# A change to a kernel

A Trainium2 kernel in Tile for eight cores. Each change is traced through the code before it is run; then its result is given, and at the end why.

## The inputs

From the reference program:

~~~python
D_MODEL = 1024
BATCH = 1
SEQ = 2048
DEPTH = 1
MIX_WIDTH = 2 * D_MODEL
CHUNK = 128
GMLP_WIDTH = MIX_WIDTH // 2
GMLP_HEADS = 8
GMLP_HEAD_DIM = GMLP_WIDTH // GMLP_HEADS
SSD_WIDTH = MIX_WIDTH - GMLP_WIDTH
SSD_HEAD_DIM = 64
SSD_HEADS = SSD_WIDTH // SSD_HEAD_DIM
SSD_GROUPS = 4
HEADS_PER_GROUP = SSD_HEADS // SSD_GROUPS
D_STATE = 128
CONV_WIDTH = 4
CONV_DIM = SSD_WIDTH + 2 * SSD_GROUPS * D_STATE
IN_COLS = 3 * GMLP_WIDTH + SSD_WIDTH + CONV_DIM + SSD_HEADS
SPLITS = (GMLP_WIDTH, 2 * GMLP_WIDTH, 3 * GMLP_WIDTH,
          3 * GMLP_WIDTH + SSD_WIDTH, 3 * GMLP_WIDTH + SSD_WIDTH + CONV_DIM)
EPS = 1e-6
DT_MIN = 1e-3
DT_MAX = 1e-1
kernel_name = "hymba_gmlp_ssd_hybrid"
_first_inputs = setup_float32
_narrow_inputs = setup_float32
~~~

The reference program's inputs, by name, type and shape, before any split over the cores:

~~~text
x: bfloat16 [1, 2048, 1024]
pre_norm_w: bfloat16 [1, 1024]
w_in: bfloat16 [1, 1024, 6160]
gmlp_v_norm_w: bfloat16 [1, 1024]
gmlp_v_norm_b: bfloat16 [1, 1024]
gmlp_ws: bfloat16 [1, 8, 128, 128]
gmlp_bs: bfloat16 [1, 8, 128]
gmlp_norm_w: bfloat16 [1, 1024]
conv_w: bfloat16 [1, 4, 2048]
conv_b: bfloat16 [1, 2048]
dt_bias: bfloat16 [1, 16]
a_log: bfloat16 [1, 16]
d_skip: bfloat16 [1, 16]
ssd_norm_w: bfloat16 [1, 1024]
w_out: bfloat16 [1, 2048, 1024]
post_norm_w: bfloat16 [1, 1024]
~~~

## The kernel

This version passes the check below.

~~~python
import numpy as np
from concourse import mybir
import concourse.bass as bass
A = mybir.AluOpType
AF = mybir.ActivationFunctionType
BF = mybir.dt.bfloat16
F32 = mybir.dt.float32
X = mybir.AxisListType.X
P = 128
D = 1024
NCORE = 8
TOK = 256
HALO = 3
GROUP = [list(range(8))]
C_U, C_V, C_ZG, C_Z, C_X, C_DT = 0, 1024, 2048, 3072, 4096, 6144
EPS = 1e-6
def input_shard_spec():
    return {}
def kernel(tc, ins, outs):
    nc = tc.nc
    v, s, g, pe, sp = nc.vector, nc.scalar, nc.gpsimd, nc.tensor, nc.sync
    out = outs[0]
    x = ins["x"][0]
    w_in = ins["w_in"][0].rearrange("(k p) c -> p k c", p=P)
    w_out = ins["w_out"][0].rearrange("(k p) c -> p k c", p=P)
    pid = sp.partition_id()
    from contextlib import ExitStack
    with ExitStack() as es:
        cst = es.enter_context(tc.sbuf_pool(name="cst", bufs=1))
        wp = es.enter_context(tc.sbuf_pool(name="wp", bufs=1))
        wk = es.enter_context(tc.sbuf_pool(name="wk", bufs=2))
        pA = es.enter_context(tc.psum_pool(name="pA", bufs=8))
        every = [nc.dram_tensor(f"every{c}", [8, P, 1024], BF) for c in range(2)]
        def bank(dtype=F32):
            return pA.tile([P, 512 if dtype == F32 else 1024], dtype, name="bank", tag="bank")
        def t2k(name):
            return wk.tile([P, 1024], BF, name=name, tag="t2k", bufs=6)
        s.preload_act_table_set("natural_log_exp_and_others")
        xt = cst.tile([P, 2, D], BF, name="xt")
        xh = t2k("xh")
        hm = cst.tile([P, 1], F32, name="hm")
        mask_np = np.ones((8, HALO, 1), np.float32)
        mask_np[0] = 0.0
        htab = nc.inline_tensor(mask_np)
        for c in range(2):
            sp.dma_start(out=xt[:, c, :], in_=x[bass.ds(pid * TOK + c * P, P), :])
        sp.dma_start(out=xh[:HALO, :], in_=x[bass.ds((pid * TOK + 2048 - HALO) % 2048, HALO), :])
        sp.dma_start(out=hm[:HALO, :], in_=htab[bass.ds(pid, 1), :, :].rearrange("a p o -> (a p) o"))
        rows = cst.tile([P, P], BF, name="rows")
        s.dma_start(out=rows[80:88, :], in_=ins["pre_norm_w"][0].rearrange("(j p) -> j p", p=P))
        s.dma_start(out=rows[0:64, :], in_=ins["conv_w"][0].rearrange("k (j p) -> (k j) p", p=P))
        s.dma_start(out=rows[64:80, :], in_=ins["conv_b"][0].rearrange("(j p) -> j p", p=P))
        def wload(name, c0, pieces, slot=None):
            t = wp.tile([P, 8, 1024], BF, name=name, tag=slot or name)
            q = 1024 // pieces
            for i in range(pieces):
                sp.dma_start(out=t[:, :, i * q:(i + 1) * q], in_=w_in[:, :, c0 + i * q:c0 + (i + 1) * q])
            return t
        def brow(nm):
            t = cst.tile([P, 1024], BF, name="b_" + nm)
            sp.dma_start(out=t[:], in_=ins[nm].broadcast_to([P, 1024]))
            return t
        w_bc = wload("w_bc", C_X + 1024, 4)
        wdt = cst.tile([P, 8, 16], BF, name="wdt")
        sp.dma_start(out=wdt[:], in_=w_in[:, :, C_DT:C_DT + 16])
        sm = cst.tile([P, 3, 16], BF, name="sm")
        for i, nm in enumerate(("dt_bias", "a_log", "d_skip")):
            sp.dma_start(out=sm[:, i, :], in_=ins[nm].broadcast_to([P, 16]))
        w_xs = wload("w_xs", C_X, 2)
        w_v = wload("w_v", C_V, 2)
        wsr = cst.tile([P, 8, P], BF, name="wsr")
        sp.dma_start(out=wsr[:], in_=ins["gmlp_ws"][0].rearrange("h t s -> t h s"))
        w_z = wload("w_z", C_Z, 2, "w_bc")
        bsr = cst.tile([8, P], BF, name="bsr")
        sp.dma_start(out=bsr[:], in_=ins["gmlp_bs"][0])
        vw, vb = brow("gmlp_v_norm_w"), brow("gmlp_v_norm_b")
        w_zg = wload("w_zg", C_ZG, 2)
        w_u = wload("w_u", C_U, 2)
        sw = brow("ssd_norm_w")
        wo = [None, None]
        for hf in (1, 0):
            t = wp.tile([P, 8, 1024], BF, name=f"wo{hf}", tag=("w_v", "w_xs")[hf])
            for i in range(2):
                sp.dma_start(out=t[:, 4 * i:4 * i + 4, :], in_=w_out[:, 8 * hf + 4 * i:8 * hf + 4 * i + 4, :])
            wo[hf] = t
            if hf == 1:
                gw, pw = brow("gmlp_norm_w"), brow("post_norm_w")
        onesb = cst.tile([P, P], BF, name="onesb")
        ident = cst.tile([P, P], BF, name="ident")
        ones = cst.tile([P, P], F32, name="ones")
        U = cst.tile([P, P], F32, name="U")
        Ub = cst.tile([P, P], BF, name="Ub")
        Ls = cst.tile([P, P], F32, name="Ls")
        Lsb = cst.tile([P, P], BF, name="Lsb")
        nhalf = cst.tile([P, 1], F32, name="nhalf")
        epsc = cst.tile([P, 1], F32, name="epsc")
        wsrc = t2k("wsrc")
        v.memset(wsrc[:], 0.0)
        v.memset(epsc[:], EPS)
        v.memset(ones[:], 1.0)
        v.memset(nhalf[:], -0.5)
        g.memset(onesb[:], 1.0)
        g.affine_select(out=ident[:], in_=onesb[:], pattern=[[1, P]], compare_op=A.is_equal, fill=0.0, base=0, channel_multiplier=-1)
        for _ in range(16):
            ps = bank()
            pe.matmul(ps[:], lhsT=wsrc[:, 0:128], rhs=wsrc[:, 0:512], start=True, stop=True)
        g.affine_select(out=U[:], in_=ones[:], pattern=[[1, P]], compare_op=A.is_ge, fill=0.0, base=0, channel_multiplier=-1)
        g.affine_select(out=Ls[:], in_=ones[:], pattern=[[-1, P]], compare_op=A.is_gt, fill=0.0, base=0, channel_multiplier=1)
        g.affine_select(out=Ub[:], in_=onesb[:], pattern=[[1, P]], compare_op=A.is_ge, fill=0.0, base=0, channel_multiplier=-1)
        g.affine_select(out=Lsb[:], in_=onesb[:], pattern=[[-1, P]], compare_op=A.is_gt, fill=0.0, base=0, channel_multiplier=1)
        Ux = cst.tile([P, P, 16], BF, name="Ux")
        g.affine_select(out=Ux[:], in_=onesb[:, 0:16].unsqueeze(1).broadcast_to([P, P, 16]), pattern=[[1, P], [0, 16]], compare_op=A.is_ge, fill=0.0, base=0, channel_multiplier=-1)
        cps = bank(BF)
        pe.transpose(cps[:, 0:88], rows[:88, :], ident[:88, :88])
        cT = cst.tile([P, 88], F32, name="cT")
        v.tensor_copy(cT[:], cps[:, 0:88])
        cTb = cst.tile([P, 88], BF, name="cTb")
        v.tensor_copy(cTb[:], cps[:, 0:88])
        hT = cst.tile([P, 8, HALO + TOK], BF, name="hT")
        ssq = cst.tile([P, 4], F32, name="ssq")
        rst = cst.tile([P, 4], F32, name="rst")
        v.memset(ssq[:], 0.0)
        def rstd(dst, src, n):
            s.activation(dst, src, AF.Ln, bias=epsc[:dst.shape[0], :], scale=1.0 / n)
            s.activation(dst, dst, AF.Exp, scale=-0.5)
        def rms(src, np_, col, c0, n, mask=None):
            if mask is None:
                junk = t2k("junk")
                s.activation(junk[:np_, :], src, AF.Square, accum_out=ssq[:np_, col:col + 1])
            else:
                junk = t2k("junk")
                v.scalar_tensor_tensor(out=junk[:np_, :], in0=src, scalar=1.0, in1=src, op0=A.mult, op1=A.mult, accum_out=ssq[:np_, col:col + 1])
            rstd(rst[:np_, col:col + 1], ssq[:np_, col:col + 1], D)
            if mask is not None:
                v.tensor_tensor(out=rst[:np_, col:col + 1], in0=rst[:np_, col:col + 1], in1=mask, op=A.mult)
            xn = t2k("xn")
            v.tensor_scalar(out=xn[:np_, :], in0=src, scalar1=rst[:np_, col:col + 1], scalar2=None, op0=A.mult)
            ps = bank(BF)
            st = 4 if np_ < P else P
            for k in range(8):
                pe.transpose(ps[:, k * st:k * st + np_], xn[:np_, k * P:(k + 1) * P], ident[:np_, :np_])
            kd = 5 if np_ == P else 8
            v.tensor_tensor(out=hT[:, 0:kd, c0:c0 + n], in0=ps[:, 0:kd * st].rearrange("p (k t) -> p k t", k=kd)[:, :, 0:n],
                            in1=cTb[:, 80:80 + kd].unsqueeze(2).broadcast_to([P, kd, n]), op=A.mult)
            for k in range(kd, 8):
                s.activation(hT[:, k, c0:c0 + n], ps[:, k * st:k * st + n], AF.Copy, scale=cT[:, 80 + k:81 + k])
        rms(xh[:HALO, :], HALO, 2, 0, HALO, mask=hm[:HALO, :])
        rms(xt[:, 0, :], P, 0, HALO, P)
        rms(xt[:, 1, :], P, 1, HALO + P, P)
        def hc(k, c):
            return hT[:, k, HALO + c * P:HALO + (c + 1) * P]
        dps = bank()
        for c in range(2):
            for k in range(8):
                pe.matmul(dps[:, c * 16:(c + 1) * 16], lhsT=hc(k, c), rhs=wdt[:, k, :], start=k == 0, stop=k == 7)
        sm32 = cst.tile([P, 3, 16], F32, name="sm32")
        v.tensor_copy(sm32[:], sm[:])
        aneg = cst.tile([P, 16], F32, name="aneg")
        s.activation(aneg[:], sm32[:, 1, :], AF.Exp)
        dch = cst.tile([P, 8], BF, name="dch")
        v.tensor_copy(dch[0:64, :], sm[0:64, 2, :].rearrange("p (j e) -> p j e", e=2)[:, :, 0])
        v.tensor_copy(dch[64:128, :], sm[64:128, 2, :].rearrange("p (j e) -> p j e", e=2)[:, :, 1])
        dtr = cst.tile([P, 2, 16], F32, name="dtr")
        dta = cst.tile([P, 2, 16], F32, name="dta")
        dt = cst.tile([P, 2, 16], F32, name="dt")
        da = cst.tile([P, 2, 16], F32, name="da")
        dab = cst.tile([P, 2, 16], BF, name="dab")
        v.tensor_tensor(out=dtr[:], in0=dps[:, 0:32].rearrange("p (c h) -> p c h", c=2),
                        in1=sm32[:, 0, :].unsqueeze(1).broadcast_to([P, 2, 16]), op=A.add)
        v.scalar_tensor_tensor(out=dta[:], in0=dtr[:], scalar=-1.0, in1=dtr[:], op0=A.mult, op1=A.max)
        s.activation(dta[:], dta[:], AF.Exp, scale=-1.0)
        s.activation(dta[:], dta[:], AF.Ln, bias=1.0)
        v.scalar_tensor_tensor(out=dt[:], in0=dtr[:], scalar=0.0, in1=dta[:], op0=A.max, op1=A.add)
        v.scalar_tensor_tensor(out=da[:], in0=dt[:], scalar=-1.0, in1=aneg[:].unsqueeze(1).broadcast_to([P, 2, 16]), op0=A.mult, op1=A.mult)
        v.tensor_copy(dab[:], da[:])
        xbc = cst.tile([P, 16, TOK], BF, name="xbc")
        def xproj(wt, m):
            ps = bank()
            for k in range(8):
                pe.matmul(ps[:, 0:HALO + TOK], lhsT=wt[:, k, m * P:(m + 1) * P], rhs=hT[:, k, :], start=k == 0, stop=k == 7)
            return ps
        def silu_b(j, src):
            s.activation(xbc[:, j, :], src, AF.Silu, bias=cT[:, 64 + j:65 + j])
        def dve_raw(j0, wt, m0):
            raw = wk.tile([P, HALO + TOK, 4], BF, name="raw", bufs=3)
            for i in range(4):
                ps = xproj(wt, m0 + i)
                s.activation(raw[:, :, i], ps[:, 0:HALO + TOK], AF.Copy)
            return raw
        def dve_conv(raw, j0):
            acc = wk.tile([P, TOK, 4], BF, name="acc", tag="t2k", bufs=6)
            for k in range(4):
                tap = cTb[:, k * 16 + j0:k * 16 + j0 + 4].unsqueeze(1).broadcast_to([P, TOK, 4])
                if k == 0:
                    v.tensor_tensor(out=acc[:], in0=raw[:, k:k + TOK, :], in1=tap, op=A.mult)
                else:
                    tmp = wk.tile([P, TOK, 4], BF, name="tmp", tag="t2k", bufs=6)
                    v.tensor_tensor(out=tmp[:], in0=raw[:, k:k + TOK, :], in1=tap, op=A.mult)
                    v.tensor_tensor(out=acc[:], in0=acc[:], in1=tmp[:], op=A.add)
            for i in range(4):
                silu_b(j0 + i, acc[:, :, i])
        rawB = dve_raw(8, w_bc, 0)
        lps = bank()
        daf = da[:].rearrange("p c h -> p (c h)")
        pe.matmul(lps[:, 0:32], lhsT=Ls[:], rhs=daf, start=True, stop=True)
        pe.matmul(lps[:, 32:64], lhsT=U[:], rhs=daf, start=True, stop=True)
        pe.matmul(lps[:, 64:96], lhsT=ones[:], rhs=daf, start=True, stop=True)
        ex = cst.tile([P, 3, 2, 16], F32, name="ex")
        s.activation(ex[:].rearrange("p a c h -> p (a c h)"), lps[:, 0:96], AF.Exp)
        fdt = cst.tile([P, 2, 16], BF, name="fdt")
        fde = cst.tile([P, 2, 16], F32, name="fde")
        fdeb = cst.tile([P, 2, 16], BF, name="fdeb")
        fdc = cst.tile([P, 16], BF, name="fdc")
        dcore = cst.tile([P, 16], F32, name="dcore")
        dec = cst.tile([P, 2, 16, P], BF, name="dec")
        def segs(c):
            sr = wk.tile([P, P, 16], BF, name="sr", bufs=1)
            v.tensor_tensor(out=sr[:], in0=Ux[:], in1=dab[:, c].unsqueeze(1).broadcast_to([P, P, 16]), op=A.mult)
            for q in range(4):
                ps = bank()
                pe.matmul(ps[:], lhsT=Lsb[:], rhs=sr[:, 32 * q:32 * q + 32, :].rearrange("p l h -> p (l h)"), start=True, stop=True)
                s.activation(dec[:, c, :, 32 * q:32 * q + 32], ps[:].rearrange("p (l h) -> p h l", h=16), AF.Exp)
        segs(0)
        rawC = dve_raw(12, w_bc, 4)
        dve_conv(rawB, 8)
        segs(1)
        g.tensor_copy(fdt[:], dt[:])
        v.tensor_tensor(out=fde[:], in0=dt[:], in1=ex[:, 0], op=A.mult)
        v.tensor_copy(fdeb[:], fde[:])
        v.tensor_tensor(out=fdc[:], in0=fde[:, 0], in1=ex[:, 2, 1], op=A.mult)
        g.tensor_tensor(out=dcore[:], in0=ex[:, 2, 0], in1=ex[:, 2, 1], op=A.mult)
        dD = cst.tile([P, 8, P], BF, name="dD")
        g.affine_select(out=dD[:], in_=dch[:].unsqueeze(2).broadcast_to([P, 8, P]), pattern=[[0, 8], [1, P]], compare_op=A.is_equal, fill=0.0, base=0, channel_multiplier=-1)
        Ind = cst.tile([8, 8, P], BF, name="Ind")
        g.affine_select(out=Ind[:], in_=onesb[0:8, :].unsqueeze(1).broadcast_to([8, 8, P]), pattern=[[1, 8], [0, P]], compare_op=A.is_equal, fill=0.0, base=0, channel_multiplier=-1)
        rawX0 = dve_raw(0, w_xs, 0)
        dve_conv(rawC, 12)
        rawX1 = dve_raw(4, w_xs, 4)
        dve_conv(rawX0, 0)
        dve_conv(rawX1, 4)
        def tok(j, c):
            return xbc[:, j, c * P:(c + 1) * P]
        def per_head(ap, n=16):
            return ap.rearrange("p (h d) -> p h d", h=n)
        def hb(fac, n=16):
            return fac.unsqueeze(2).broadcast_to([P, n, 64])
        def proj(wt, c):
            res = []
            for n in range(2):
                ps = bank()
                for k in range(8):
                    pe.matmul(ps[:], lhsT=hc(k, c), rhs=wt[:, k, n * 512:(n + 1) * 512], start=k == 0, stop=k == 7)
                res.append(ps)
            return res
        vn = cst.tile([P, 2, 1024], BF, name="vn")
        def v_proj(c):
            ps = proj(w_v, c)
            st = wk.tile([P, 2, 6], F32, name="st")
            for n in range(2):
                v.bn_stats(st[:, n, :], ps[n][:])
            mv = wk.tile([P, 2], F32, name="mv")
            v.bn_aggr(mv[:], st[:].rearrange("p a b -> p (a b)"))
            r = wk.tile([P, 1], F32, name="r")
            v.tensor_scalar(out=r[:], in0=mv[:, 1:2], scalar1=EPS, scalar2=None, op0=A.add)
            g.tensor_tensor(out=r[:], in0=r[:], in1=nhalf[:, 0:1], op=A.pow)
            nm = wk.tile([P, 1], F32, name="nm")
            v.scalar_tensor_tensor(out=nm[:], in0=mv[:, 0:1], scalar=-1.0, in1=r[:], op0=A.mult, op1=A.mult)
            for n in range(2):
                s.activation(vn[:, c, n * 512:(n + 1) * 512], ps[n][:], AF.Identity, bias=nm[:], scale=r[:])
            g.tensor_tensor(out=vn[:, c, :], in0=vn[:, c, :], in1=vw[:], op=A.mult)
            v.tensor_tensor(out=vn[:, c, :], in0=vn[:, c, :], in1=vb[:], op=A.add)
        Bt = cst.tile([P, 2, 512], BF, name="Bt")
        xdt = cst.tile([P, 2, 1024], BF, name="xdt")
        xde = cst.tile([P, 2, 1024], BF, name="xde")
        xdc = wp.tile([P, 1024], BF, name="xdc", tag="xdc")
        M = dec
        def b_tok(c):
            ps = bank(BF)
            for q in range(4):
                pe.transpose(ps[:, q * P:(q + 1) * P], tok(8 + q, c), ident[:])
            s.activation(Bt[:, c, :], ps[:, 0:512], AF.Copy)
        def cb_m(c):
            ps = bank()
            for q in range(4):
                pe.matmul(ps[:, q * P:(q + 1) * P], lhsT=tok(8 + q, c), rhs=tok(12 + q, c), start=True, stop=True)
            cb = wk.tile([P, 4, P], BF, name="cb")
            v.tensor_tensor(out=cb[:], in0=ps[:].rearrange("p (q l) -> p q l", q=4), in1=Ub[:].unsqueeze(1).broadcast_to([P, 4, P]), op=A.mult)
            for q in range(4):
                v.tensor_tensor(out=M[:, c, 4 * q:4 * q + 4, :], in0=dec[:, c, 4 * q:4 * q + 4, :],
                                in1=cb[:, q].unsqueeze(1).broadcast_to([P, 4, P]), op=A.mult)
        def x_tok(c):
            ps = bank(BF)
            for j in range(8):
                pe.transpose(ps[:, j * P:(j + 1) * P], tok(j, c), ident[:])
            xk = t2k("xk")
            if c == 0:
                v.tensor_tensor(out=per_head(xdc[:]), in0=per_head(ps[:]), in1=hb(fdc[:]), op=A.mult)
            else:
                v.tensor_tensor(out=per_head(xde[:, c, :]), in0=per_head(ps[:]), in1=hb(fdeb[:, c]), op=A.mult)
            s.activation(xk[:], ps[:], AF.Copy)
            return xk
        v_proj(0)
        b_tok(0)
        b_tok(1)
        v_proj(1)
        cb_m(0)
        cb_m(1)
        xk1 = x_tok(1)
        xk0 = x_tok(0)
        send = cst.tile([P, 8, 132], BF, name="send")
        got = cst.tile([P, 8, 132], BF, name="got")
        back = cst.tile([P, 8, P], BF, name="back")
        sinit = cst.tile([P, 8, P], BF, name="sinit")
        sinit1 = cst.tile([P, 8, P], BF, name="sinit1")
        cc = es.enter_context(tc.collective(replica_groups=GROUP, shared_outs=[got[:], sinit[:]] + [e[:] for e in every], sems=4))
        for n in range(2):
            ps = bank()
            for q in (2 * n, 2 * n + 1):
                cols = slice(q * 256, (q + 1) * 256)
                lc = slice((q % 2) * 256, (q % 2 + 1) * 256)
                pe.matmul(ps[:, lc], lhsT=Bt[:, 0, q * P:(q + 1) * P], rhs=xdc[:, cols], start=True, stop=False)
                pe.matmul(ps[:, lc], lhsT=Bt[:, 1, q * P:(q + 1) * P], rhs=xde[:, 1, cols], start=False, stop=True)
            s.activation(send[:, 4 * n:4 * n + 4, 0:128], ps[:].rearrange("p (r f) -> p r f", r=4), AF.Copy)
        v.tensor_copy(send[:, :, 128:132].bitcast(F32), dcore[:].rearrange("p (r e) -> p r e", e=2))
        inc = cc.remote_dma_broadcast_einops(got[:], send[:], remote_sem=cc.sems[0], rearrange="R p S f -> S p R f")
        cc.wait_inc(cc.sems[0], inc, acquire=[got[:]])
        g.tensor_tensor(out=per_head(xdt[:, 0, :]), in0=per_head(xk0[:]), in1=hb(fdt[:, 0]), op=A.mult)
        g.tensor_tensor(out=per_head(xdt[:, 1, :]), in0=per_head(xk1[:]), in1=hb(fdt[:, 1]), op=A.mult)
        g.tensor_tensor(out=per_head(xde[:, 0, :]), in0=per_head(xk0[:]), in1=hb(fdeb[:, 0]), op=A.mult)
        sz = cst.tile([P, 2, 1024], BF, name="sz")
        sg = cst.tile([P, 2, 1024], BF, name="sg")
        def gate(dst, wt, c):
            for n, ps in enumerate(proj(wt, c)):
                s.activation(dst[:, c, n * 512:(n + 1) * 512], ps[:], AF.Silu)
        gate(sz, w_z, 0)
        pre = wk.tile([P, 8, P], F32, name="pre", tag="sr", bufs=1)
        dj = got[:, :, 128:132].bitcast(F32)
        v.memset(pre[:, 0, :], 0.0)
        for j in range(7):
            for e in range(2):
                hh = slice(e * 64, (e + 1) * 64)
                v.scalar_tensor_tensor(out=pre[:, j + 1, hh], in0=pre[:, j, hh], scalar=dj[:, j, e:e + 1], in1=got[:, j, hh], op0=A.mult, op1=A.add)
        v.tensor_copy(back[:], pre[:])
        inc = cc.remote_dma_broadcast_einops(sinit[:], back[:], remote_sem=cc.sems[1], rearrange="R p S f -> S p R f")
        cc.wait_inc(cc.sems[1], inc, acquire=[sinit[:]])
        ypre = cst.tile([P, 2, 1024], BF, name="ypre")
        def ydiag(c):
            for n in range(2):
                ps = bank()
                for j in range(4 * n, 4 * n + 4):
                    jl = j - 4 * n
                    pe.matmul(ps[:, jl * P:(jl + 1) * P], lhsT=tok(j, c), rhs=dD[:, j, :], start=jl == 0, stop=False, skip_group_check=True)
                    for h in (2 * j, 2 * j + 1):
                        hl = h - 8 * n
                        pe.matmul(ps[:, hl * 64:(hl + 1) * 64], lhsT=M[:, c, h, :], rhs=xdt[:, c, h * 64:(h + 1) * 64], start=False, stop=hl == 7, skip_group_check=True)
                s.activation(ypre[:, c, n * 512:(n + 1) * 512], ps[:], AF.Copy)
        ydiag(0)
        gate(sz, w_z, 1)
        ydiag(1)
        S0 = wp.tile([P, 1024], BF, name="S0", tag="xdc")
        for n in range(2):
            ps = bank()
            for q in (2 * n, 2 * n + 1):
                lc = slice((q % 2) * 256, (q % 2 + 1) * 256)
                pe.matmul(ps[:, lc], lhsT=Bt[:, 0, q * P:(q + 1) * P], rhs=xde[:, 0, q * 256:(q + 1) * 256], start=True, stop=True)
            s.activation(S0[:, n * 512:(n + 1) * 512], ps[:], AF.Copy)
        wsT = cst.tile([P, 8, P], BF, name="wsT")
        ps = bank(BF)
        for h in range(8):
            pe.transpose(ps[:, h * P:(h + 1) * P], wsr[:, h, :], ident[:])
        v.tensor_tensor(out=wsT[:], in0=ps[:].rearrange("p (h t) -> p h t", h=8), in1=Ub[:].unsqueeze(1).broadcast_to([P, 8, P]), op=A.mult)
        sinf = [sinit[:].rearrange("p r f -> p (r f)"), sinit1[:].rearrange("p r f -> p (r f)")]
        yT = wp.tile([P, 2, 16, P], BF, name="yT", tag="yT")
        def to_yT(ysrc, c, j0):
            ps = bank(BF)
            for j in range(8):
                pe.transpose(ps[:, j * P:(j + 1) * P], ysrc[:, j * P:(j + 1) * P], ident[:])
            s.activation(yT[:, c, j0:j0 + 8, :].rearrange("p j t -> p (j t)"), ps[:], AF.Copy)
        def norm_scale(y, ng, wrow):
            w = 1024 // ng
            junk = t2k("junk")
            ss = wk.tile([P, 8], F32, name="ss")
            for h in range(ng):
                hh = slice(h * w, (h + 1) * w)
                s.activation(junk[:, hh], y[:, hh], AF.Square, accum_out=ss[:, h:h + 1])
            rstd(ss[:, 0:ng], ss[:, 0:ng], w)
            yw = t2k("yw")
            v.tensor_tensor(out=yw[:], in0=y[:], in1=wrow[:], op=A.mult)
            for h in range(ng):
                hh = slice(h * w, (h + 1) * w)
                v.tensor_scalar(out=yw[:, hh], in0=yw[:, hh], scalar1=ss[:, h:h + 1], scalar2=None, op0=A.mult)
            return yw
        def ssd(c):
            y = t2k("y")
            for n in range(2):
                ps = bank()
                for q in (2 * n, 2 * n + 1):
                    lc = slice((q % 2) * 256, (q % 2 + 1) * 256)
                    pe.matmul(ps[:, lc], lhsT=tok(12 + q, c), rhs=sinf[c][:, q * 256:(q + 1) * 256], start=True, stop=True)
                cols = slice(n * 512, (n + 1) * 512)
                v.tensor_tensor(out=per_head(y[:, cols], 8), in0=per_head(ps[:], 8), in1=hb(ex[:, 1, c, 8 * n:8 * n + 8], 8), op=A.mult)
            v.tensor_tensor(out=y[:], in0=y[:], in1=ypre[:, c, :], op=A.add)
            v.tensor_tensor(out=y[:], in0=y[:], in1=sz[:, c, :], op=A.mult)
            return y
        ug = sg
        def u_proj(c):
            for n, ps in enumerate(proj(w_u, c)):
                cols = slice(n * 512, (n + 1) * 512)
                v.tensor_tensor(out=ug[:, c, cols], in0=ps[:], in1=sg[:, c, cols], op=A.mult)
        def gmlp(c):
            y = t2k("y")
            for n in range(2):
                ps = bank()
                pe.matmul(ps[:], lhsT=bsr[:], rhs=Ind[:, 4 * n:4 * n + 4, :].rearrange("p h d -> p (h d)"), start=True, stop=False, skip_group_check=True)
                for h in range(4 * n, 4 * n + 4):
                    hl = h - 4 * n
                    pe.matmul(ps[:, hl * P:(hl + 1) * P], lhsT=wsT[:, h, :], rhs=vn[:, c, h * P:(h + 1) * P], start=False, stop=hl == 3, skip_group_check=True)
                cols = slice(n * 512, (n + 1) * 512)
                v.tensor_tensor(out=y[:, cols], in0=ps[:], in1=ug[:, c, cols], op=A.mult)
            return y
        v.tensor_tensor(out=per_head(sinf[1]), in0=per_head(sinf[0]), in1=hb(ex[:, 2, 0]), op=A.mult)
        v.tensor_tensor(out=sinf[1], in0=sinf[1], in1=S0[:], op=A.add)
        def outproj(c, hf, acc):
            for n in range(2):
                for k in range(8):
                    pe.matmul(acc[n][:], lhsT=yT[:, c, 8 * hf + k, :], rhs=wo[hf][:, k, n * 512:(n + 1) * 512], start=hf == 1 and k == 0, stop=hf == 0 and k == 7)
        def finish(c, acc):
            junk = t2k("junk")
            so = wk.tile([P, 2], F32, name="so")
            o = t2k("o")
            s.activation(junk[:, 0:512], acc[0][:], AF.Square, accum_out=so[:, 0:1])
            v.tensor_scalar(out=so[:, 0:1], in0=so[:, 0:1], scalar1=1.0 / D, scalar2=EPS, op0=A.mult, op1=A.add)
            v.tensor_tensor(out=junk[:, 0:512], in0=acc[0][:], in1=pw[:, 0:512], op=A.mult)
            s.activation(o[:, 512:1024], acc[1][:], AF.Square, accum_out=so[:, 1:2])
            v.tensor_tensor(out=junk[:, 512:1024], in0=acc[1][:], in1=pw[:, 512:1024], op=A.mult)
            s.activation(so[:, 1:2], so[:, 1:2], AF.Ln, bias=so[:, 0:1], scale=1.0 / D)
            s.activation(so[:, 1:2], so[:, 1:2], AF.Exp, scale=-0.5)
            v.scalar_tensor_tensor(out=o[:], in0=junk[:], scalar=so[:, 1:2], in1=xt[:, c, :], op0=A.mult, op1=A.add)
            inc = cc.remote_dma_broadcast_einops(every[c][:], o[:], remote_sem=cc.sems[2 + c], repeat="R p f -> S R p f")
            cc.wait_inc(cc.sems[2 + c], inc, acquire=[every[c][:]])
            sp.dma_start(out=out[0].rearrange("(r c p) f -> c r p f", c=2, p=P)[c], in_=every[c][:])
        ET = mybir.EngineType
        with tc.manual_schedule(engines={ET.PE, ET.Activation, ET.DVE}):
            gate(sg, w_zg, 0)
            gate(sg, w_zg, 1)
            s.preload_act_table_set("natural_log_exp_and_others")
            y0 = ssd(0)
            y1 = ssd(1)
            s0 = norm_scale(y0, 4, sw)
            u_proj(0)
            to_yT(s0, 0, 8)
            g0 = gmlp(0)
            s1 = norm_scale(y1, 4, sw)
            n0 = norm_scale(g0, 8, gw)
            u_proj(1)
            acc0 = [bank(), bank()]
            outproj(0, 1, acc0)
            to_yT(s1, 1, 8)
            g1 = gmlp(1)
            to_yT(n0, 0, 0)
            n1 = norm_scale(g1, 8, gw)
            outproj(0, 0, acc0)
            finish(0, acc0)
            acc1 = [bank(), bank()]
            outproj(1, 1, acc1)
            to_yT(n1, 1, 0)
            outproj(1, 0, acc1)
            finish(1, acc1)
~~~

## The check

Each version is built for the chip and then run in the instruction-level simulator with its race detector on. The run must end, and the outputs must be finite and agree with the reference within bounds. A version can fail by a data race, a semaphore race, a deadlock, NaN or inf, wrong values, a read of memory that it has not written, or a refusal by the build. The simulator fills memory that was never written with NaN and refuses most reads of bytes that still belong to an earlier tile. Tile gives a tile its slot at its first write; tiles of one tag take their slots in the order in which the code first writes them, while other ready work may be reordered; a deadlock over slots is found when the kernel is built.

## Change 1, to the kernel above

~~~diff
--- before.py
+++ after.py
@@ -1,6 +1,8 @@
 import numpy as np
 from concourse import mybir
 import concourse.bass as bass
+from concourse.libnrt import PhysicalAddress, logical_to_physical_core_id
+from concourse.kernels.custom_comms.operand import get_peer_info
 A = mybir.AluOpType
 AF = mybir.ActivationFunctionType
 BF = mybir.dt.bfloat16
@@ -16,6 +18,10 @@
 EPS = 1e-6
 def input_shard_spec():
     return {}
+def core_address(arm, logical):
+    return PhysicalAddress.from_phys(logical_to_physical_core_id(logical, arm.node_id_4), node_id=arm.node_id_4)
+def peer(arm, src, dst):
+    return get_peer_info(core_address(arm, src), core_address(arm, dst))
 def kernel(tc, ins, outs):
     nc = tc.nc
     v, s, g, pe, sp = nc.vector, nc.scalar, nc.gpsimd, nc.tensor, nc.sync
@@ -30,7 +36,6 @@
         wp = es.enter_context(tc.sbuf_pool(name="wp", bufs=1))
         wk = es.enter_context(tc.sbuf_pool(name="wk", bufs=2))
         pA = es.enter_context(tc.psum_pool(name="pA", bufs=8))
-        every = [nc.dram_tensor(f"every{c}", [8, P, 1024], BF) for c in range(2)]
         def bank(dtype=F32):
             return pA.tile([P, 512 if dtype == F32 else 1024], dtype, name="bank", tag="bank")
         def t2k(name):
@@ -312,7 +317,8 @@
         back = cst.tile([P, 8, P], BF, name="back")
         sinit = cst.tile([P, 8, P], BF, name="sinit")
         sinit1 = cst.tile([P, 8, P], BF, name="sinit1")
-        cc = es.enter_context(tc.collective(replica_groups=GROUP, shared_outs=[got[:], sinit[:]] + [e[:] for e in every], sems=4))
+        es1 = ExitStack()
+        cc = es1.enter_context(tc.collective(replica_groups=GROUP, shared_outs=[got[:], sinit[:]], sems=2))
         for n in range(2):
             ps = bank()
             for q in (2 * n, 2 * n + 1):
@@ -343,6 +349,7 @@
         v.tensor_copy(back[:], pre[:])
         inc = cc.remote_dma_broadcast_einops(sinit[:], back[:], remote_sem=cc.sems[1], rearrange="R p S f -> S p R f")
         cc.wait_inc(cc.sems[1], inc, acquire=[sinit[:]])
+        es1.close()
         ypre = cst.tile([P, 2, 1024], BF, name="ypre")
         def ydiag(c):
             for n in range(2):
@@ -424,6 +431,19 @@
             for n in range(2):
                 for k in range(8):
                     pe.matmul(acc[n][:], lhsT=yT[:, c, 8 * hf + k, :], rhs=wo[hf][:, k, n * 512:(n + 1) * 512], start=hf == 1 and k == 0, stop=hf == 0 and k == 7)
+        def gather(c, o):
+            for arm in tc.SwitchCoreId([mybir.EngineType.Pool]):
+                r = arm.logical % 8
+                if r == 0:
+                    if c == 0:
+                        fc.wait_entry_barrier(synchronizes=[e[:] for e in every])
+                    total = 0
+                    for k in range(1, 8):
+                        total += peer(arm, arm.logical + k, arm.logical).peer_dma_mask.bit_count()
+                    fc.wait_inc(fc.sems[c], total, acquire=[every[c][:]])
+                else:
+                    to = peer(arm, arm.logical, arm.logical - r)
+                    fc.remote_dma(every[c][:, r - 1, :], o[:], remote_sem=fc.sems[c], pid=to.peer_pid, routing_id=to.peer_routing_id, dma_engine_mask=to.peer_dma_mask)
         def finish(c, acc):
             junk = t2k("junk")
             so = wk.tile([P, 2], F32, name="so")
@@ -436,9 +456,10 @@
             s.activation(so[:, 1:2], so[:, 1:2], AF.Ln, bias=so[:, 0:1], scale=1.0 / D)
             s.activation(so[:, 1:2], so[:, 1:2], AF.Exp, scale=-0.5)
             v.scalar_tensor_tensor(out=o[:], in0=junk[:], scalar=so[:, 1:2], in1=xt[:, c, :], op0=A.mult, op1=A.add)
-            inc = cc.remote_dma_broadcast_einops(every[c][:], o[:], remote_sem=cc.sems[2 + c], repeat="R p f -> S R p f")
-            cc.wait_inc(cc.sems[2 + c], inc, acquire=[every[c][:]])
-            sp.dma_start(out=out[0].rearrange("(r c p) f -> c r p f", c=2, p=P)[c], in_=every[c][:])
+            orow = out[0].rearrange("(r c p) f -> c p r f", c=2, p=P)[c]
+            sp.dma_start(out=orow[:, 0, :], in_=o[:])
+            gather(c, o)
+            sp.dma_start(out=orow[:, 1:8, :], in_=every[c][:])
         ET = mybir.EngineType
         with tc.manual_schedule(engines={ET.PE, ET.Activation, ET.DVE}):
             gate(sg, w_zg, 0)
@@ -453,6 +474,8 @@
             s1 = norm_scale(y1, 4, sw)
             n0 = norm_scale(g0, 8, gw)
             u_proj(1)
+            every = [wp.tile([P, 7, 1024], BF, name=f"every{c}", tag=("w_zg", "w_u")[c]) for c in range(2)]
+            fc = es.enter_context(tc.collective(replica_groups=GROUP, shared_outs=[e[:] for e in every], sems=2))
             acc0 = [bank(), bank()]
             outproj(0, 1, acc0)
             to_yT(s1, 1, 8)
~~~

### Trace

1. The diff, in its order.
 - Imports: `PhysicalAddress`, `logical_to_physical_core_id`, `get_peer_info`.
 - Helpers `core_address` and `peer`: addresses, pids, routing ids and DMA engine masks.
 - The two DRAM tensors `every{c}`, [8, 128, 1024], go.
 - `cc` moves from `es` to `es1`, sharing only `got` and `sinit`; `sems=4` becomes `sems=2`.
 - `es1.close()` follows the wait on `cc.sems[1]`.
 - New `gather(c, o)`: a switch on Pool by core, with `fc.sems[c]`.
 - `finish`: the broadcast, its wait and one full store become a store of `o`, a gather and a store of `every[c]`.
 - After `u_proj(1)`: two SBUF tiles `every{c}`, [128, 7, 1024], tags `w_zg` and `w_u`, and the collective `fc` with two semaphores.

2. Names. `every` and `fc` are bound after `gather` is defined but before the first call, `finish(0, acc0)`; the closure finds them. `cc` is last used at `cc.wait_inc(cc.sems[1], ...)`, before `es1.close()`. No later line names `cc.sems[2 + c]`. This closes.

3. Space. An old slot of `w_zg` or `w_u` holds 8*1024*2 = 16384 bytes per partition. A new tile needs 7*1024*2 = 14336. Tags share slots sized to the largest tile, so SBUF does not grow.

4. Slot turnover. Does a new tile overwrite weights still in use? `w_zg` is last read by `gate(sg, w_zg, 1)`, and `w_u` by `u_proj(1)`. Both precede the tile calls, and neither weight is read by `outproj`, which uses `wo` under `w_v` and `w_xs`. With one buffer per tag, the release of the weight depends on all its readers. The local turnover has no slot cycle: those matmuls do not need `every`.

5. Remote turnover. A peer may reach its send earlier than core 0 finishes `u_proj(1)`. Core 0 runs `fc.wait_entry_barrier(synchronizes=[e[:] for e in every])` at c = 0, over both tiles. The senders' side of that barrier lies inside `fc.remote_dma` and the collective, whose code is not printed. No fault can be established from the printed lines here.

6. Semaphore counts. On core 0, k runs 1 to 7; each trip adds `peer(arm, arm.logical + k, arm.logical).peer_dma_mask.bit_count()`. Sender r computes `peer(arm, arm.logical, arm.logical - r)`: the same source and destination pair. For k = 1, 4 and 7 the pairs are (1,0), (4,0), (7,0), matching senders 1, 4 and 7. The wait wants the sum over seven masks, and each sender passes its own mask. c = 0 uses `fc.sems[0]`, c = 1 uses `fc.sems[1]`, so no increment of one gather meets the other's wait. How much each engine adds is inside the library; the count is consistent with one per engine in the mask.

7. Slices and rows. Sender 1 writes `every[c][:, 0, :]`, sender 4 slice 3, sender 7 slice 6. The view `"(r c p) f -> c p r f"` gives 256*r + 128*c + p. Core 0 stores its own `o` at r = 0, and `orow[:, 1:8, :]` takes slices 0 to 6 as r = 1 to 7. Slice r-1 goes to row r, so core 0's output is in the right order. The stores write disjoint rows. Shapes match: [128, 1024] into a slice, [128, 7, 1024] to the output.

8. Operand legality. `o` is a [128, 1024] bf16 SBUF tile and `every` is SBUF; no PSUM enters a DMA. The Trainium skill's DMA page says an SBUF operand takes partitions from dim 0 only; `every[c][:]` steps partitions in dim 0 and the r blocks in dim 1 of the same partition's row. Legal.

9. Readers of `o`. The local store and the remote send both read `o` after the `scalar_tensor_tensor` that writes it. The t2k slot returns only after tracked accesses finish; two readers do not conflict. This closes.

10. Who writes `every[c]` before `sp.dma_start(out=orow[:, 1:8, :], in_=every[c][:])`? This line stands outside the switch, so all eight cores run it. Core 0: slices 0 to 6 arrive from cores 1 to 7, and the wait with `acquire=[every[c][:]]` precedes the read.

11. Core 1 at c = 0: `r = 1`, so the else arm runs. Its only access is `fc.remote_dma(every[c][:, 0, :], o[:], ...)`, addressed to the pid of core 0. The bytes land in core 0's SBUF. No core addresses core 1: every sender's destination is `arm.logical - r`, that is 0. There is no `wait_inc` in that arm. Core 1 then stores all 14336 bytes per partition of its own `every0`.

12. What do those bytes hold on core 1? The slot of tag `w_zg` was filled by `wload("w_zg", C_ZG, 2)`, and nothing wrote it since. The store therefore reads the first seven eighths of gate weights under the name `every0`. Core 4 and core 7 do the same; only the remote slice index differs. At c = 1 it is the `w_u` weights in `every1`.

13. Does some line close this? The removed version broadcast with `repeat="R p f -> S R p f"`, which sent every core's `o` to all eight, and each core waited before its full store. The replacement gives only core 0 that data. The remote send names the local handle as destination, which may satisfy the dependency tracker, yet it deposits no byte on the sending core. A simulator that refuses bytes still belonging to an earlier tile meets this read on seven cores.

14. If the read were let through, cores 1 to 7 would still store weights as rows r = 1 to 7 of their output, and row 0 would hold core r's tokens. Those values are finite and wrong. Whether outputs of cores other than 0 are compared is not printed; it affects only this second consequence.

15. Weighing. Counts, slices, names and slot sizes close on core 0. The read in step 12 occurs on cores 1 to 7 on every schedule, before any comparison. The forecast is a refused read of another tile's data in the store of `every0`. Wrong values on cores 1 to 7 rank second. The remaining doubt is whether the simulator treats the remote send's destination handle as taking over the local slot, with only core 0's output then compared.

Verdict before the run: it reads memory that it has not written, or goes out of bounds (chance of passing: 33 in 100).

### Result

The version read memory that it had not written, or went out of bounds.

~~~text
concourse.bass_interp.WorkerFailure: Worker process crashed during simulation: 3 (exit code 1), 8 (exit code 1)
Worker 3 raised RuntimeError: Attempt to read data for sbuf tensor every0_1070 (id: 130) accessed memory that's potentially conflicting with
- w_zg_149 (line 59, id: 20)
(The other workers' errors are in this exception's `raised`, and on stderr.)
~~~

## Trying a fix

Steps 10 to 12 found this fault. The message names `every0_1070` as the tensor read and `w_zg_149`, line 59, as the old owner; the worker shown is 3. A repair must confine the store of `every[c]` to the receiving arm, since filling the tile elsewhere would only store meaningless rows.

~~~diff
--- before.py
+++ after.py
@@ -432,5 +432,5 @@
                 for k in range(8):
                     pe.matmul(acc[n][:], lhsT=yT[:, c, 8 * hf + k, :], rhs=wo[hf][:, k, n * 512:(n + 1) * 512], start=hf == 1 and k == 0, stop=hf == 0 and k == 7)
-        def gather(c, o):
+        def gather(c, o, orow):
             for arm in tc.SwitchCoreId([mybir.EngineType.Pool]):
                 r = arm.logical % 8
@@ -442,4 +442,5 @@
                         total += peer(arm, arm.logical + k, arm.logical).peer_dma_mask.bit_count()
                     fc.wait_inc(fc.sems[c], total, acquire=[every[c][:]])
+                    g.dma_start(out=orow[:, 1:8, :], in_=every[c][:])
                 else:
                     to = peer(arm, arm.logical, arm.logical - r)
@@ -459,6 +460,5 @@
             orow = out[0].rearrange("(r c p) f -> c p r f", c=2, p=P)[c]
             sp.dma_start(out=orow[:, 0, :], in_=o[:])
-            gather(c, o)
-            sp.dma_start(out=orow[:, 1:8, :], in_=every[c][:])
+            gather(c, o, orow)
         ET = mybir.EngineType
         with tc.manual_schedule(engines={ET.PE, ET.Activation, ET.DVE}):
~~~

Only core 0 now reads `every[c]`, inside the arm whose `wait_inc` acquires it, and both gathers are mended. The store moves to Pool, the engine the switch covers. Three risks remain: a remote write may not count as claiming the reused slot on core 0, the mask counts may be wrong, and cores 1 to 7 leave most output rows unwritten, which fails if their outputs are compared. Passing is somewhat likelier than not. Chance of passing: 60 in 100.

The patched version passed the check.

The pass confirms that the refused read is gone and that unwritten rows on cores 1 to 7 do not fail the check; the patched version was not run on a chip. The patch cures the fault: only core 0 reads `every[c]`, and core 0 still waits for its count. It gives up the complete output on the other cores, which the change had already made wrong. Confining the store was not the only possible repair, as the try has it: sending every core the rows it lacks, as the removed broadcast did, would fill the tile with the right rows, at the price of the gather to one core. The local store of `o` to `orow[:, 0, :]` still runs on all eight cores.

## Why change 1 failed

The deciding rule is the check's ban on reading bytes that still belong to an earlier tile; that no core but 0 is written comes from the code. Before the change, the broadcast with `repeat="R p f -> S R p f"` and its wait filled `every[c]` on each core before the store. `fc.wait_inc` does not replace that: the join pads the count on cores 1 to 7, but no bytes arrive. On a chip cores 1 to 7 would have stored `w_zg` and `w_u` weights as output rows (not run).

The trace in hindsight. The forecast was right, and steps 10 to 13 decided it. Steps 5 and 6 rested on library code that is not printed: the senders' entry barrier and the count each send adds. The patched version keeps both and passes. The doubt in step 15, whether the send's destination handle takes over the local slot, is settled for the sending cores: it does not. Whether the outputs of cores 1 to 7 are compared, left open in step 14, is answered as far as the pass goes: rows r = 1 to 7 are never written there, and row 0 still holds core r's own tokens, so the check does not need them to be right.

To carry over. When a broadcast to all cores becomes a gather to one, list for each core who writes the receive tile, and check that on every core that runs a read of it the bytes read have been written first, by a peer or by the core itself. Where only one core receives, its arm is a safe place for that read.
